# A change to a kernel

A Trainium2 kernel in Tile for eight cores. Each change is traced through the code before it is run; then its result is given, and at the end why.

## The inputs

From the reference program:

~~~python
D_MODEL = 1024
BATCH = 1
SEQ = 1024
DEPTH = 2
DEC_BATCH = 1
DEC_SEQ = 1024
PAST_LEN = 128
HEAD_DIM = 64
A_HEADS = 8
B_HEADS = 8
B_KV_HEADS = 2
A_WIDTH = A_HEADS * HEAD_DIM
B_WIDTH = B_HEADS * HEAD_DIM
B_KV_WIDTH = B_KV_HEADS * HEAD_DIM
MIX_WIDTH = A_WIDTH + B_WIDTH
ATTN_IN = 3 * A_WIDTH + B_WIDTH + 2 * B_KV_WIDTH + MIX_WIDTH
DILATED_PATTERNS = ((128, 1), (512, 4), (2048, 16))
ROPE_THETA = 500000.0
ROPE_DIM = HEAD_DIM // 4
AXIAL_THETA = 10000.0
GRID_W = 64
Q_BLOCK = 128
POOL_WINDOWS = (2, 4, 8, 16)
POOL_GROUPS = 4
POOL_WIDTH = D_MODEL
POOL_GROUP_DIM = POOL_WIDTH // POOL_GROUPS
NORM_EPS = 1e-6
NEG_INF = -1e30
kernel_name = 'hybrid_dilated_axial_pool_encoder'
_drawn_inputs = setup_float32
def setup_float32(seed: int = 0) -> dict:
    key = jax.random.key(0)
    ks = jax.random.split(key, 20)
    n_attn = (DEPTH + 1) // 2
    n_pool = DEPTH // 2
    f32 = jnp.float32
    nrm = lambda k, shp: jax.random.normal(k, shp, f32)
    return {
        'x_prompt': nrm(ks[0], (BATCH, SEQ, D_MODEL)),
        'x_sample': nrm(ks[1], (DEC_BATCH, DEC_SEQ, D_MODEL)),
        'c_prompt': nrm(ks[2], (BATCH, D_MODEL)),
        'c_sample': nrm(ks[3], (DEC_BATCH, D_MODEL)),
        'ada_w': nrm(ks[4], (DEPTH, D_MODEL, 3 * D_MODEL)) * (0.3 * D_MODEL ** -0.5),
        'ada_b': nrm(ks[5], (DEPTH, 3 * D_MODEL)) * 0.01,
        'pre_norm': 1.0 + 0.05 * nrm(ks[6], (DEPTH, D_MODEL)),
        'post_norm': 1.0 + 0.05 * nrm(ks[7], (DEPTH, D_MODEL)),
        'attn_w_in': nrm(ks[8], (n_attn, D_MODEL, ATTN_IN)) * D_MODEL ** -0.5,
        'attn_q_norm': 1.0 + 0.05 * nrm(ks[9], (n_attn, HEAD_DIM)),
        'attn_k_norm': 1.0 + 0.05 * nrm(ks[10], (n_attn, HEAD_DIM)),
        'attn_w_out': nrm(ks[11], (n_attn, MIX_WIDTH, D_MODEL)) * MIX_WIDTH ** -0.5,
        'pool_w_in': nrm(ks[12], (n_pool, D_MODEL, 2 * POOL_WIDTH)) * D_MODEL ** -0.5,
        'pool_w_grp': nrm(ks[13], (n_pool, POOL_GROUPS, POOL_GROUP_DIM, POOL_GROUP_DIM)) * POOL_GROUP_DIM ** -0.5,
        'pool_scale': 1.0 + 0.1 * nrm(ks[14], (n_pool, POOL_WIDTH)),
        'pool_w_out': nrm(ks[15], (n_pool, POOL_WIDTH, D_MODEL)) * POOL_WIDTH ** -0.5,
    }
def setup_float32(seed=0):
    import zlib
    import numpy as np
    out = dict(_drawn_inputs(seed))
    spreads = {}
    factors = {'ada_b': 3.244,
     'pre_norm': 3.012,
     'post_norm': 4.116,
     'attn_q_norm': 8.0,
     'attn_k_norm': 8.0,
     'pool_scale': 3.119}
    for name, (base, spread) in spreads.items():
        noise = np.random.default_rng([zlib.crc32(name.encode()), seed]).standard_normal(out[name].shape)
        drawn = base * np.exp(spread * noise) if base else spread * noise
        out[name] = __import__('jax').numpy.asarray(drawn.astype(out[name].dtype))
    for name, factor in factors.items():
        out[name] = (out[name] * factor).astype(out[name].dtype)
    return out
def setup_inputs():
    return {k: jnp.asarray(v).astype(jnp.bfloat16) for k, v in setup_float32(0).items()}
~~~

## The kernel

This version passes the check below.

~~~python
import contextlib
import numpy as np
import concourse.bass as bass
from concourse import mybir
from concourse.replica_groups import get_cc_xor_peer_info
F32 = mybir.dt.float32
BF = mybir.dt.bfloat16
H16 = mybir.dt.float16
ACT = mybir.ActivationFunctionType
ALU = mybir.AluOpType
AX = mybir.AxisListType
ET = mybir.EngineType
GROUPS = [list(range(8))]
MESH = ("core_a", "core_b", "hbm")
NT = 144
LNEXP = "natural_log_exp_and_others"
def input_shard_spec():
    return {"ada_w": (None, None, MESH), "ada_b": (None, MESH)}
def _bf(a):
    import ml_dtypes
    return np.ascontiguousarray(a.astype(ml_dtypes.bfloat16))
def _h(a):
    return np.ascontiguousarray(a.astype(np.float16))
def _tables():
    t = np.arange(1024, dtype=np.float64)
    T = {}
    inv = 500000.0 ** (-np.arange(0, 16, 2) / 16.0)
    ang = t[None, :] * inv[:, None]
    c = np.ones((64, 1024))
    s = np.zeros((64, 1024))
    c[0:8] = np.cos(ang)
    c[8:16] = np.cos(ang)
    s[0:8] = np.sin(ang)
    s[8:16] = -np.sin(ang)
    pa = np.zeros((128, 128))
    for h in (0, 64):
        for i in range(8):
            pa[h + i + 8, h + i] = 1
            pa[h + i, h + i + 8] = 1
    T["cA"] = _h(np.concatenate([c, c]))
    T["sA"] = _h(np.concatenate([s, s]))
    inv = 10000.0 ** (-np.arange(0, 32, 2) / 32.0)
    row = np.floor(t / 64)
    col = t % 64
    c = np.zeros((64, 1024))
    s = np.zeros((64, 1024))
    pb = np.zeros((64, 64))
    for o, pos in ((0, row), (32, col)):
        ang = pos[None, :] * inv[:, None]
        c[o:o + 16] = np.cos(ang)
        c[o + 16:o + 32] = np.cos(ang)
        s[o:o + 16] = -np.sin(ang)
        s[o + 16:o + 32] = np.sin(ang)
        for i in range(16):
            pb[o + i + 16, o + i] = 1
            pb[o + i, o + i + 16] = 1
    T["cB"] = _h(np.concatenate([c, c]))
    T["sB"] = _h(np.concatenate([s, s]))
    e64 = np.eye(64)
    z = np.zeros((64, 64))
    pbd = np.block([[pb, z], [z, pb]])
    dup_i = np.zeros((128, 128))
    dup_i[0:64] = np.concatenate([e64, e64], 1)
    dup_p = np.zeros((128, 128))
    dup_p[0:64] = np.concatenate([pb, pb], 1)
    on = np.kron(np.eye(2), np.ones((64, 64))) / 64.0
    ond = np.zeros((128, 128))
    ond[0:64] = 1 / 64.0
    ident = np.eye(128)
    onesH = np.zeros((128, 64))
    onesH[:, 0:16] = 1
    onesH[:, 48:64] = 1
    T["mh"] = _h(np.concatenate([ident, pa, pbd, dup_i, dup_p, on, ond, np.ones((128, 128)), onesH], 1))
    T["mb"] = _bf(np.concatenate([ident, ident * (-1.0 / 64)], 1))
    p = np.arange(128)[:, None]
    cc = np.arange(256)[None, :]
    nat = (cc - p >= 0) & (cc - p <= 128)
    NEG = -60000.0
    mult = []
    for b in range(2):
        d = 128 * b + p - cc
        mult.append((np.abs(d) <= 64).astype(int) + (d % 4 == 0))
    mult = np.stack(mult, 1)
    lg = np.where(mult == 0, NEG, np.where(mult == 2, np.log(2.0), 0.0))
    mx = np.where(mult == 0, NEG, 0.0)
    nm = np.where(nat, 0.0, NEG)
    T["mk"] = _h(np.concatenate([nm, lg.reshape(128, 512), mx.reshape(128, 512)], 1))
    pc = np.zeros((8, 128, 530))
    for r in range(8):
        tt = 128 * r + np.arange(128)
        for g, w in enumerate((1, 2, 4, 8)):
            cnt = np.clip(tt + w, 0, 1024) - np.clip(tt - w, 0, 1024)
            pc[r, :, 128 * g:128 * g + 128] = 1.0 / cnt
        m = np.ones(16)
        if r == 0:
            m[0:8] = 0
        if r == 7:
            m[8:16] = 0
        pc[r, :, 512:528] = m
        pc[r, :, 528] = 1.0 - r // 4
        pc[r, :, 529] = r // 4
    T["pc"] = _h(pc)
    return T
def kernel(tc, ins, outs):
    nc = tc.nc
    T = {k: nc.inline_tensor(v, name="tb_" + k) for k, v in _tables().items()}
    es = contextlib.ExitStack()
    with es:
        es.enter_context(nc.allow_non_contiguous_dma("small vectors"))
        es.enter_context(nc.allow_low_precision("fp16/bf16 operands"))
        es.enter_context(tc.manual_schedule(engines={ET.PE, ET.Activation, ET.DVE, ET.SP}))
        _body(tc, nc, T, ins, outs, es)
def _body(tc, nc, T, ins, outs, es):
    W = es.enter_context(tc.sbuf_pool(name="w", bufs=1))
    PS = es.enter_context(tc.psum_pool(name="ps", bufs=1))
    E = es.enter_context(tc.sbuf_pool(name="early", bufs=1))
    S1 = es.enter_context(tc.sbuf_pool(name="scr", bufs=2))
    mm, act, vec = nc.tensor.matmul, nc.scalar.activation, nc.vector
    def po(name):
        return [PS.tile([128, 512], F32, name=f"{name}_{hf}", tag="o", bufs=4) for hf in range(2)]
    def pst(name, shape=(128, 512), dt=F32):
        return PS.tile(list(shape), dt, name=name, tag="st", bufs=2)
    def pmx(name, shape=(128, 512), dt=F32):
        return PS.tile(list(shape), dt, name=name, tag="mx", bufs=2)
    QB, KV, QA, KA, VA, GA, GB = range(7)
    cT = W.tile([128, 2, 8], BF, name="cT")
    for q, k in enumerate(("c_prompt", "c_sample")):
        nc.sync.dma_start(out=cT[:, q, :], in_=ins[k][0].rearrange("(p k) -> p k", k=8))
    adaw = [E.tile([128, 8, 384], BF, name="adaw0", tag="big3"), W.tile([128, 8, 384], BF, name="adaw1", tag="aw")]
    nc.sync.dma_start(out=adaw[0][:], in_=ins["ada_w"][0].rearrange("(p k) n -> p k n", k=8))
    mh = W.tile([128, 8 * 128 + 64], H16, name="mh")
    mb = W.tile([128, 256], BF, name="mb")
    xb = E.tile([128, 8, 1024], BF, name="xb", tag="big0")
    win = W.tile([128, 8, 7, 128], BF, name="win")
    wsrc = ins["attn_w_in"][0].rearrange("(k p) n -> p k n", p=128)
    x0 = [W.tile([128, 1024], BF, name=f"x0_{s}") for s in range(2)]
    rope = W.tile([128, 4, 1024], H16, name="rope")
    adab = W.tile([128, 2, 3], BF, name="adab")
    vecs = W.tile([128, 5, 8], BF, name="vecs")
    gn = W.tile([128, 2], BF, name="gn")
    pc = W.tile([128, 530], H16, name="pc")
    VEC = (("pre_norm", 0), ("pre_norm", 1), ("post_norm", 0), ("post_norm", 1), ("pool_scale", 0))
    def lvec(eng, i):
        k, l = VEC[i]
        eng.dma_start(out=vecs[:, i, :], in_=ins[k][l].rearrange("(k p) -> p k", p=128))
    nc.scalar.dma_start(out=adab[:, 0, :], in_=ins["ada_b"][0].rearrange("(c p) -> p c", p=128))
    nc.scalar.dma_start(out=mh[:, 0:128], in_=T["mh"][:, 0:128])
    for arm in tc.SwitchCoreId([ET.SP], n=128):
        r = arm.logical % 8
        src = (ins["x_prompt"] if r < 4 else ins["x_sample"])[0].rearrange("(i p) n -> p i n", p=128)
        for q in range(4):
            nc.sync.dma_start(out=xb[:, 2 * q:2 * q + 2, :], in_=src[:, 2 * q:2 * q + 2, :])
        nc.sync.dma_start(out=pc[:, 512:530], in_=T["pc"][r, :, 512:530])
    lvec(nc.sync, 0)
    ident = mh[:, 0:128]
    permA, permB = mh[:, 128:256], mh[:, 256:384]
    onesB, ones = mh[:, 640:768], mh[:, 896:1024]
    identb, nident = mb[:, 0:128], mb[:, 128:256]
    small = W.tile([128, 64], F32, name="small")
    mhalf = small[:, 0:8]
    nc.gpsimd.memset(small[:, 0:8], -0.5)
    epst = small[:, 8:9]
    vec.memset(epst, 1e-6)
    A = es2 = None
    es2 = contextlib.ExitStack()
    A = es2.enter_context(tc.sbuf_pool(name="attn", bufs=1))
    S2 = es2.enter_context(tc.sbuf_pool(name="scr2", bufs=2))
    SP_ = es2.enter_context(tc.sbuf_pool(name="p", bufs=4))
    late = []
    def aug(nm, val, eng):
        t = A.tile([128, 1024], H16, name=nm)
        def f():
            eng.memset(t[64:128, :], 0.0)
            if val:
                eng.memset(t[64:65, :], val)
        if eng is vec:
            f()
        else:
            late.append(f)
        return t
    kBa = aug("kBa", 64.0, vec)
    qBa = [aug(f"qBa{h}", 0.0, vec) for h in range(2)]
    kAa = [aug(f"kAa{h}", 64.0, nc.gpsimd) for h in range(2)]
    qAa = [aug(f"qAa{h}", 0.0, nc.gpsimd) for h in range(2)]
    mzB = A.tile([128, 2, 8, 65], BF, name="mzB")
    nc.gpsimd.memset(mzB[:], 0.0)
    mzA = A.tile([128, 2, 16, 65], BF, name="mzA")
    mxp = A.tile([128, 2, 8, 2], F32, name="mxp")
    vnA = [A.tile([128, 8, 128], BF, name=f"vnA{h}") for h in range(2)]
    vcA = [A.tile([128, 8, 128], BF, name=f"vcA{h}") for h in range(2)]
    vB = [A.tile([128, 8, 128], BF, name=f"vB{h}") for h in range(2)]
    y = [A.tile([128, 8, 128], BF, name=f"y{g}") for g in range(2)]
    ya = [W.tile([128, 8, 128], BF, name=f"ya{g}") for g in range(2)]
    scs = W.tile([128, 2, 8], F32, name="scs")
    tnh = W.tile([128, 2, 8], F32, name="tnh")
    act(tnh[:], cT[:], ACT.Tanh, scale=0.5)
    nc.scalar.preload_act_table_set(LNEXP)
    vec.scalar_tensor_tensor(out=scs[:], in0=tnh[:], scalar=1.0, in1=cT[:], op0=ALU.add, op1=ALU.mult)
    scf = W.tile([128, 8, 2], H16, name="scf")
    vec.tensor_scalar(out=scf[:].rearrange("p k s -> p s k"), in0=scs[:], scalar1=0.5, scalar2=None, op0=ALU.mult)
    modl = [W.tile([128, 3, 2], F32, name=f"modl{l}") for l in range(2)]
    moda = [W.tile([128, 8, 3, 2], F32, name=f"moda{l}") for l in range(2)]
    def ada_mm(l, pm, ct):
        for k in range(8):
            mm(pm[:, ct, :], lhsT=adaw[l][:, k, 128 * ct:128 * ct + 128], rhs=scf[:, k, :], start=(k == 0), stop=(k == 7))
    def ada_send(l, pm):
        vec.tensor_tensor(out=modl[l][:], in0=pm[:], in1=adab[:, l, :].unsqueeze(2).to_broadcast([128, 3, 2]), op=ALU.add)
        if l == 0:
            vec.tensor_copy(win[:, 0:1, QB, 0:1].rearrange("p a b -> p (a b)"), modl[0][:, 0, 0:1])
        with tc.collective(replica_groups=GROUPS, shared_outs=[moda[l][:]], sems=1) as cc:
            inc = cc.remote_dma_broadcast_einops(moda[l][:], modl[l][:], remote_sem=cc.sems[0], repeat="R p c s -> S p R c s")
            cc.wait_inc(cc.sems[0], inc, acquire=[moda[l][:]])
    pm = pst("pm0", (128, 3, 2))
    for ct in range(3):
        ada_mm(0, pm, ct)
    ada_send(0, pm)
    for f in late:
        f()
    for arm in tc.SwitchCoreId([ET.SP], n=128):
        r = arm.logical % 8
        s, j = r // 4, r % 4
        def wl(ct, col, n=128, o=0):
            nc.sync.dma_start(out=win[:, :, ct, o:o + n], in_=wsrc[:, :, col:col + n])
        wl(QB, 1536 + 128 * j)
        wl(KV, 2048 + 64 * (j // 2), 64, 0)
        wl(KV, 2176 + 64 * (j // 2), 64, 64)
        nc.sync.dma_start(out=mh[:, 128:], in_=T["mh"][:, 128:])
        for o in (0, 64):
            nc.sync.dma_start(out=gn[o:o + 64, 0:1], in_=ins["attn_q_norm"][0].rearrange("(p o) -> p o", o=1))
        nc.sync.dma_start(out=gn[0:64, 1:2], in_=ins["attn_k_norm"][0].rearrange("(p o) -> p o", o=1))
        for i, k in enumerate(("cB", "sB")):
            nc.sync.dma_start(out=rope[:, i, :], in_=T[k][:])
        nc.sync.dma_start(out=mb[:], in_=T["mb"][:])
        wl(QA, 128 * j)
        wl(KA, 512 + 128 * j)
        for i, k in enumerate(("cA", "sA")):
            nc.sync.dma_start(out=rope[:, 2 + i, :], in_=T[k][:])
        wl(GB, 2304 + 512 + 128 * j)
        nc.sync.dma_start(out=adab[:, 1, :], in_=ins["ada_b"][1].rearrange("(c p) -> p c", p=128))
        nc.sync.dma_start(out=adaw[1][:], in_=ins["ada_w"][1].rearrange("(p k) n -> p k n", k=8))
        wl(VA, 1024 + 128 * j)
        wl(GA, 2304 + 128 * j)
        for q, xx in enumerate((ins["x_prompt"], ins["x_sample"])):
            nc.sync.dma_start(out=x0[q][:], in_=xx[0, 128 * r:128 * r + 128, :])
    for arm in tc.SwitchCoreId([ET.SP], n=128):
        nc.sync.dma_start(out=pc[:, 0:512], in_=T["pc"][arm.logical % 8, :, 0:512])
    mk = W.tile([128, 1280], H16, name="mk")
    nc.sync.dma_start(out=mk[:], in_=T["mk"][:])
    for i in range(1, 5):
        lvec(nc.sync, i)
    ssx = W.tile([128, 8], F32, name="ssx")
    rsx = W.tile([128, 8], F32, name="rsx")
    xn = E.tile([128, 8, 1024], H16, name="xn", tag="big1")
    hT = E.tile([128, 8, 1024], H16, name="hT", tag="big3")
    ph = [[PS.tile([128, 2, 512], H16, name=f"ph{hf}{kk}", tag=("o", ("st", "mx")[kk % 2])[hf], bufs=(4, 2)[hf]) for kk in range(4)] for hf in range(2)]
    def x_stats(q):
        i = 2 * q
        scr = S1.tile([128, 1024], BF, name="scr")
        act(scr[:], xb[:, i, :], ACT.Square, accum_out=ssx[:, i:i + 1])
        scr = S1.tile([128, 1024], BF, name="scr")
        vec.tensor_tensor_reduce(out=scr[:], in0=xb[:, i + 1, :], in1=xb[:, i + 1, :], op0=ALU.mult, op1=ALU.add, scale=1.0, scalar=0.0, accum_out=ssx[:, i + 1:i + 2])
        sl = slice(i, i + 2)
        act(rsx[:, sl], ssx[:, sl], ACT.Ln, scale=1.0 / 1024, bias=epst)
        act(rsx[:, sl], rsx[:, sl], ACT.Exp, scale=-0.5)
    def x_n(i):
        if i == 7:
            act(xn[:, i, :], xb[:, i, :], ACT.Copy, scale=rsx[:, i:i + 1])
        else:
            (nc.gpsimd if i in (1, 3) else vec).tensor_scalar(out=xn[:, i, :], in0=xb[:, i, :], scalar1=rsx[:, i:i + 1], scalar2=None, op0=ALU.mult)
    def x_tr(i):
        c = 128 * (i % 4)
        for k in range(8):
            nc.tensor.transpose(ph[i // 4][k // 2][:, k % 2, c:c + 128], xn[:, i, 128 * k:128 * k + 128], ident)
    a0 = W.tile([128, 8], F32, name="a0")
    m0v = moda[0][:].rearrange("p r c s -> p (r c) s")
    selF = W.tile([128, 2], F32, name="selF")
    gs = W.tile([128, 2], F32, name="gs")
    pk = W.tile([128, 4, 8], F32, name="pk")
    def pick_mod():
        vec.tensor_scalar(out=pk[:, 0:2, :], in0=m0v[:, 0:16, 0].rearrange("p (a k) -> p a k", a=2), scalar1=selF[:, 0:1], scalar2=None, op0=ALU.mult)
        vec.scalar_tensor_tensor(out=pk[:, 2:4, :], in0=m0v[:, 0:16, 1].rearrange("p (a k) -> p a k", a=2), scalar=selF[:, 1:2], in1=pk[:, 0:2, :], op0=ALU.mult, op1=ALU.add)
        vec.scalar_tensor_tensor(out=a0[:], in0=pk[:, 3, :], scalar=1.0, in1=vecs[:, 0, :], op0=ALU.add, op1=ALU.mult)
    sh0 = pk[:, 2, :]
    KORD = (0, 2, 1, 3, 4, 6, 5, 7)
    def h_half(hf, ks=KORD):
        sl = slice(512 * hf, 512 * hf + 512)
        for k in ks:
            src = ph[hf][k // 2][:, k % 2, :]
            if k % 4 < 2 or k == 7:
                vec.tensor_scalar(out=hT[:, k, sl], in0=src, scalar1=a0[:, k:k + 1], scalar2=sh0[:, k:k + 1], op0=ALU.mult, op1=ALU.add)
            else:
                act(hT[:, k, sl], src, ACT.Identity, scale=a0[:, k:k + 1], bias=sh0[:, k:k + 1])
    def proj_half(o, ct, hf):
        for k in KORD:
            mm(o[hf][:], lhsT=win[:, k, ct, :], rhs=hT[:, k, 512 * hf:512 * hf + 512], start=(k == KORD[0]), stop=(k == KORD[-1]))
    x_stats(0)
    x_stats(1)
    x_n(0)
    x_n(1)
    x_stats(2)
    x_n(2)
    x_n(3)
    x_stats(3)
    for i in (4, 5, 6, 7):
        x_n(i)
    for i in (0, 2, 1, 4, 5, 3, 6, 7):
        x_tr(i)
    vec.tensor_copy(selF[:], pc[:, 528:530])
    pick_mod()
    nc.gpsimd.memset(mzA[:], 0.0)
    for h in range(2):
        o1 = 64 * (1 - h)
        for t in (vB[h], vnA[h], vcA[h]):
            nc.gpsimd.memset(t[:, :, o1:o1 + 64], 1.0)
    hal = [W.tile([128, 2, 64], H16, name=f"hal{q}") for q in range(2)]
    for q in range(2):
        nc.gpsimd.memset(hal[q][:], 0.0)
    eb = [W.tile([128, 2, 64], H16, name=f"eb{q}") for q in range(2)]
    h_half(0)
    oqb, okv = po("pjQB"), po("pjKV")
    proj_half(oqb, QB, 0)
    h_half(1)
    vec.tensor_scalar(out=gs[:, 0:1], in0=gn[:, 0:1], scalar1=0.125, scalar2=None, op0=ALU.mult)
    vec.tensor_copy(gs[0:64, 1:2], gn[0:64, 1:2])
    proj_half(okv, KV, 0)
    pwsrc = ins["pool_w_in"][0].rearrange("(k p) n -> p k n", p=128)
    sqt = {nm: S1.tile([128, 1024], BF, name="sq" + nm, tag="scr") for nm in "qk"}
    rst = {nm: A.tile([128, 1024], H16, name="rs" + nm) for nm in "qk"}
    qg = A.tile([128, 1024], H16, name="qg", tag="base", bufs=2)
    kg = A.tile([128, 1024], H16, name="kg", tag="base", bufs=2)
    vTB = A.tile([128, 1024], BF, name="vTB")
    rt = {}
    def b_evac(nm, o, np_, hf):
        sl = slice(512 * hf, 512 * hf + 512)
        if nm == "q":
            vec.tensor_scalar(out=qg[:, sl], in0=o[hf][:], scalar1=gs[:, 0:1], scalar2=None, op0=ALU.mult)
        elif hf:
            vec.tensor_scalar(out=kg[0:64, sl], in0=o[hf][0:64, :], scalar1=gs[0:64, 1:2], scalar2=None, op0=ALU.mult)
        else:
            act(kg[0:64, sl], o[hf][0:64, :], ACT.Copy, scale=gs[0:64, 1:2])
        act(sqt[nm][0:np_, sl], o[hf][0:np_, :], ACT.Square)
        rt[nm, hf] = t2 = S2.tile([128, 512], H16, name="rt2", tag="rt2", bufs=3)
        nc.gpsimd.tensor_tensor(out=t2[0:np_, :], in0=(qg if nm == "q" else kg)[0:np_, sl], in1=rope[0:np_, 0, sl], op=ALU.mult)
    def b_mm(nm, np_, hf):
        sl = slice(512 * hf, 512 * hf + 512)
        pq = pmx(f"pq{nm}{hf}")
        mm(pq[0:np_, :], lhsT=onesB[0:np_, 0:np_], rhs=sqt[nm][0:np_, sl], start=True, stop=True)
        pp = pst(f"pp{nm}{hf}")
        base = qg if nm == "q" else kg
        mm(pp[0:np_, :], lhsT=permB[0:np_, 0:np_], rhs=base[0:np_, sl], start=True, stop=True)
        ln = S2.tile([128, 512], F32, name="ln", tag="f5", bufs=4)
        act(ln[0:np_, :], pq[0:np_, :], ACT.Ln, bias=epst[0:np_, :])
        act(rst[nm][0:np_, sl], ln[0:np_, :], ACT.Exp, scale=-0.5)
        t2 = rt[nm, hf]
        t1 = S2.tile([128, 512], H16, name="rt1")
        vec.tensor_tensor(out=t1[0:np_, :], in0=pp[0:np_, :], in1=rope[0:np_, 1, sl], op=ALU.mult)
        t3 = S2.tile([128, 512], H16, name="rt3")
        vec.tensor_tensor(out=t3[0:np_, :], in0=t1[0:np_, :], in1=t2[0:np_, :], op=ALU.add)
        for h, o in enumerate(qBa if nm == "q" else [kBa]):
            hs = slice(64 * h, 64 * h + 64)
            vec.tensor_tensor(out=o[0:64, sl], in0=t3[hs, :], in1=rst[nm][hs, sl], op=ALU.mult)
    b_evac("q", oqb, 128, 0)
    b_evac("k", okv, 64, 0)
    proj_half(oqb, QB, 1)
    b_mm("q", 128, 0)
    b_evac("q", oqb, 128, 1)
    proj_half(okv, KV, 1)
    b_evac("k", okv, 64, 1)
    b_mm("k", 64, 0)
    def smaxB(h, i, kh):
        ss = pmx(f"sb{h}{i}{kh}")
        mm(ss[:], lhsT=qBa[h][:, 128 * i:128 * i + 128], rhs=kBa[:, 512 * kh:512 * kh + 512], start=True, stop=True)
        vec.tensor_reduce(out=mxp[:, h, i, kh:kh + 1], in_=ss[:], axis=AX.X, op=ALU.max)
    def rowB(h):
        vec.tensor_tensor(out=mzB[:, h, :, 64], in0=mxp[:, h, :, 0], in1=mxp[:, h, :, 1], op=ALU.max)
        for hf in range(2):
            pr = pmx(f"prB{h}{hf}")
            for c in range(4):
                mm(pr[0:65, 128 * c:128 * c + 128], lhsT=mzB[:, h, 4 * hf + c, :], rhs=nident, start=True, stop=True)
            (nc.scalar.copy, vec.tensor_copy)[hf](qBa[h][64:65, 512 * hf:512 * hf + 512], pr[64:65, :])
    class Bg:
        def __init__(self):
            self.q, self.late = [], []
        def add(self, f):
            self.q.append(f)
        def at(self, d, f):
            self.late.append([d, f])
        def step(self, n=1):
            for _ in range(n):
                for e in list(self.late):
                    e[0] -= 1
                    if e[0] < 0:
                        self.late.remove(e)
                        e[1]()
                if self.q:
                    self.q.pop(0)()
        def drain(self):
            while self.q or self.late:
                self.step()
    bg = Bg()
    def add_proj(ct, nm, evac):
        cell = {}
        def piece(hf, k):
            def f():
                if "o" not in cell:
                    cell["o"] = po("pj" + nm)
                o = cell["o"]
                mm(o[hf][:], lhsT=win[:, k, ct, :], rhs=hT[:, k, 512 * hf:512 * hf + 512], start=(k == 0), stop=(k == 7))
                if k == 7:
                    evac(o, hf)
            return f
        for hf in range(2):
            for k in range(8):
                bg.add(piece(hf, k))
    def evacA(nm, augs, scale):
        base = A.tile([128, 1024], H16, name=nm + "0", tag="base", bufs=2)
        def f(o, hf):
            sl = slice(512 * hf, 512 * hf + 512)
            if scale == 1.0:
                nc.scalar.copy(base[:, sl], o[hf][:])
            else:
                nc.scalar.mul(base[:, sl], o[hf][:], scale)
            t1 = S2.tile([128, 512], H16, name="rt1")
            bg.at(2, lambda: vec.tensor_tensor(out=t1[:], in0=base[:, sl], in1=rope[:, 3, sl], op=ALU.mult))
            t2 = S2.tile([128, 512], H16, name="rt2", tag="rt2", bufs=3)
            nc.gpsimd.tensor_tensor(out=t2[:], in0=base[:, sl], in1=rope[:, 2, sl], op=ALU.mult)
            cell = {}
            def r1():
                cell["pp"] = pp = pst(f"pp{nm}{hf}")
                mm(pp[:], lhsT=permA, rhs=t1[:], start=True, stop=False)
                mm(pp[:], lhsT=ident, rhs=t2[:], start=False, stop=True)
            def r2():
                for h in range(2):
                    nc.scalar.copy(augs[h][0:64, sl], cell["pp"][64 * h:64 * h + 64, :])
            bg.at(8, r1)
            bg.at(9, r2)
        return f
    sg = [None, None]
    def evac_gate(g, nm):
        sg[g] = A.tile([128, 1024], BF, name="sg" + nm)
        th = S1.tile([128, 1024], BF, name="th", tag="scr")
        def f(o, hf):
            sl = slice(512 * hf, 512 * hf + 512)
            act(th[:, sl], o[hf][:], ACT.Tanh, scale=0.5)
            bg.at(4, lambda: vec.scalar_tensor_tensor(out=sg[g][:, sl], in0=th[:, sl], scalar=1.0, in1=o[hf][:], op0=ALU.add, op1=ALU.mult))
        return f
    def normalise(o, h, g):
        vs, ds = slice(64 * h, 64 * h + 64), slice(64 * (1 - h), 64 * (1 - h) + 64)
        sls = [slice(512 * hf, 512 * hf + 512) for hf in range(2)]
        t = {}
        def ln(hf):
            t["l", hf] = S2.tile([128, 512], F32, name="lnd", tag="f5", bufs=4)
            act(t["l", hf][vs, :], o[hf][ds, :], ACT.Ln)
        def ex(hf):
            t["r", hf] = S2.tile([128, 512], BF, name="rd", tag="rd", bufs=2)
            act(t["r", hf][vs, :], t["l", hf][vs, :], ACT.Exp, scale=-1.0)
        def og(hf):
            t["g", hf] = S2.tile([128, 512], BF, name="rg", tag="rg", bufs=2)
            vec.scalar_tensor_tensor(out=t["g", hf][vs, :], in0=o[hf][vs, :], scalar=0.5, in1=sg[g][vs, sls[hf]], op0=ALU.mult, op1=ALU.mult)
        def fin_(hf):
            vec.tensor_tensor(out=y[g][vs, 4 * hf:4 * hf + 4, :].rearrange("p s t -> p (s t)"), in0=t["g", hf][vs, :], in1=t["r", hf][vs, :], op=ALU.mult)
        return [lambda: (ln(0), og(1)), lambda: (ln(1), og(0)), lambda: (ex(0), fin_(0)), lambda: (ex(1), fin_(1))]
    def exchange(g):
        with tc.collective(replica_groups=GROUPS, shared_outs=[ya[g][:]], sems=1) as cc:
            inc = cc.remote_dma_broadcast_einops(ya[g][:], y[g][:], remote_sem=cc.sems[0], rearrange="R p S t -> S p R t")
            cc.wait_inc(cc.sems[0], inc, acquire=[ya[g][:]])
    def attnB(h, o):
        pend = None
        for k in range(8):
            for hf in range(2):
                st = pst(f"stB{h}{k}{hf}")
                mm(st[:], lhsT=kBa[:, 128 * k:128 * k + 128], rhs=qBa[h][:, 512 * hf:512 * hf + 512], start=True, stop=True)
                p = SP_.tile([128, 512], BF, name="pB")
                act(p[:], st[:], ACT.Exp)
                yield
                if pend:
                    pend()
                def pend(p=p, k=k, hf=hf):
                    mm(o[hf][:], lhsT=vB[h][:, k, :], rhs=p[:], start=(k == 0), stop=(k == 7))
        yield
        pend()
    maskN = mk[:, 0:256]
    maskL = mk[:, 256:768].rearrange("p (b c) -> p b c", b=2)
    maskX = mk[:, 768:1280].rearrange("p (b c) -> p b c", b=2)
    qc = [qAa[h][:].rearrange("p (t r) -> p r t", r=4) for h in range(2)]
    kc = [kAa[h][:].rearrange("p (t r) -> p r t", r=4) for h in range(2)]
    def nat_range(i):
        lo = max(128 * i - 64, 0)
        hi = min(128 * i + 192, 1024)
        return lo, hi, lo - (128 * i - 64)
    def smaxA(h, u):
        ss = pmx(f"sa{u}{h}", (128, 2, 256))
        todo = []
        for q in range(2):
            idx = 2 * u + q
            if idx < 8:
                lo, hi, o = nat_range(idx)
                n = hi - lo
                l, rr, msk = qAa[h][:, 128 * idx:128 * idx + 128], kAa[h][:, lo:hi], maskN[:, o:o + n]
            else:
                r, b = (idx - 8) // 2, (idx - 8) % 2
                n = 256
                l, rr, msk = qc[h][:, r, 128 * b:128 * b + 128], kc[h][:, r, :], maskX[:, b, :]
            mm(ss[:, q, 0:n], lhsT=l, rhs=rr, start=True, stop=True)
            todo.append((q, n, msk, idx))
        for q, n, msk, idx in todo:
            sc = S2.tile([128, 256], BF, name="sascr")
            vec.tensor_tensor_reduce(out=sc[:, 0:n], in0=ss[:, q, 0:n], in1=msk, op0=ALU.add, op1=ALU.max,
                                     scale=1.0, scalar=-1e30, accum_out=mzA[:, h, idx, 64:65])
    def rowA(h, hf):
        sl = slice(512 * hf, 512 * hf + 512)
        pn = pmx(f"prN{h}{hf}")
        for c in range(4):
            mm(pn[0:65, 128 * c:128 * c + 128], lhsT=mzA[:, h, 4 * hf + c, :], rhs=nident, start=True, stop=True)
        tn = S2.tile([65, 512], F32, name="tn", tag="f5", bufs=4)
        nc.scalar.copy(tn[64:65, :], pn[64:65, :])
        pq = pmx(f"prC{h}{hf}", (128, 128, 4))
        for r in range(4):
            mm(pq[0:65, :, r], lhsT=mzA[:, h, 8 + 2 * r + hf, :], rhs=nident, start=True, stop=True)
        vec.tensor_tensor(out=qAa[h][64:65, sl], in0=tn[64:65, :], in1=pq[64:65].rearrange("p a b -> p (a b)"), op=ALU.min)
    def attnA(h, o):
        oc = [o[hf][:].rearrange("p (t r) -> p r t", r=4) for hf in range(2)]
        first = [True, True]
        def pv(ob, lhsT, rhs, bank):
            mm(ob, lhsT=lhsT, rhs=rhs, start=first[bank], stop=True, skip_group_check=True)
            first[bank] = False
        pend = []
        for u in range(8):
            st = pst(f"stA{h}{u}", (128, 2, 256))
            for q in range(2):
                if u < 4:
                    i = 2 * u + q
                    lo, hi, c0 = nat_range(i)
                    n = hi - lo
                    mm(st[:, q, c0:c0 + n], lhsT=ident, rhs=maskN[:, c0:c0 + n], start=True, stop=False, skip_group_check=True)
                    mm(st[:, q, c0:c0 + n], lhsT=kAa[h][:, 128 * i:128 * i + 128], rhs=qAa[h][:, lo:hi], start=False, stop=True, skip_group_check=True)
                else:
                    r, b = u - 4, q
                    mm(st[:, q, :], lhsT=ident, rhs=maskL[:, b, :], start=True, stop=False, skip_group_check=True)
                    mm(st[:, q, :], lhsT=kc[h][:, r, 128 * b:128 * b + 128], rhs=qc[h][:, r, :], start=False, stop=True, skip_group_check=True)
            p = SP_.tile([128, 2, 256], BF, name="pB")
            lo_ = 64 if u == 0 else 0
            hi_ = 448 if u == 3 else 512
            pf, sf = p[:].rearrange("p a b -> p (a b)"), st[:].rearrange("p a b -> p (a b)")
            act(pf[:, lo_:hi_], sf[:, lo_:hi_], ACT.Exp)
            yield
            if len(pend) > 1:
                pend.pop(0)()
            def pvs(p=p, u=u):
                for q in range(2):
                    if u < 4:
                        i = 2 * u + q
                        lo, hi, c0 = nat_range(i)
                        for bank in range(2):
                            a, b = max(lo, 512 * bank), min(hi, 512 * bank + 512)
                            if a < b:
                                pv(o[bank][:, a - 512 * bank:b - 512 * bank], vnA[h][:, i, :], p[:, q, c0 + a - lo:c0 + b - lo], bank)
                    else:
                        r = u - 4
                        for bank in range(2):
                            pv(oc[bank][:, r, :], vcA[h][:, 2 * r + q, :], p[:, q, 128 * bank:128 * bank + 128], bank)
            pend.append(pvs)
        for f in pend:
            yield
            f()
    add_proj(QA, "QA", evacA("qa", qAa, 0.125))
    add_proj(KA, "KA", evacA("ka", kAa, 1.0))
    add_proj(GB, "GB", evac_gate(1, "b"))
    bg.step(6)
    b_mm("q", 128, 1)
    bg.step(2)
    b_mm("k", 64, 1)
    for hf in range(2):
        nc.scalar.copy(vTB[64:128, 512 * hf:512 * hf + 512], okv[hf][64:128, :])
    bg.step(4)
    pwout = E.tile([128, 8, 1024], BF, name="pwout", tag="big0")
    nc.sync.dma_start(out=pwout[:], in_=ins["pool_w_out"][0].rearrange("(k p) n -> p k n", p=128))
    pwinu = E.tile([128, 8, 1024], BF, name="pwinu", tag="big1")
    nc.sync.dma_start(out=pwinu[:], in_=pwsrc[:, :, 0:1024])
    pwing = E.tile([128, 8, 1024], BF, name="pwing", tag="big2")
    nc.sync.dma_start(out=pwing[:], in_=pwsrc[:, :, 1024:2048])
    order = [(i, 0) for i in range(4)] + [(i, 1) for i in range(4)] + [(i, kh) for i in range(4, 8) for kh in range(2)]
    for i, kh in order:
        smaxB(0, i, kh)
        bg.step(2)
    pvb = pst("pvb", (128, 8, 64), BF)
    for i in range(8):
        nc.tensor.transpose(pvb[:, i, :], vTB[64:128, 128 * i:128 * i + 128], identb[64:128, 64:128])
    rowB(0)
    for h in range(2):
        nc.scalar.copy(vB[h][:, :, 64 * h:64 * h + 64], pvb[:])
    pm1 = pst("pm1", (128, 3, 2))
    for ct in range(3):
        ada_mm(1, pm1, ct)
    ada_send(1, pm1)
    wgrp = W.tile([128, 4, 2, 256], BF, name="wgrp", tag="aw")
    nc.sync.dma_start(out=wgrp[:], in_=ins["pool_w_grp"][0].rearrange("g (k p) n -> p g k n", p=128))
    bg.drain()
    G = W.tile([128, 2, 2, 8], H16, name="G")
    a1 = W.tile([128, 2, 8], F32, name="a1")
    s1 = W.tile([128, 2, 8], F32, name="s1")
    psc = W.tile([128, 8], F32, name="psc")
    Gb = W.tile([128, 4, 1024], H16, name="Gb")
    DR = es.enter_context(tc.tile_pool(name="dram", bufs=1, space=bass.MemoryType.DRAM))
    def mod_vectors():
        mv = [moda[l][:].rearrange("p r c s -> p (r c) s") for l in range(2)]
        for s in range(2):
            for l in range(2):
                vec.tensor_tensor(out=G[:, l, s, :], in0=mv[l][:, 16:24, s], in1=vecs[:, 2 + l, :], op=ALU.mult)
            vec.tensor_copy(s1[:, s, :], mv[1][:, 0:8, s])
            vec.scalar_tensor_tensor(out=a1[:, s, :], in0=mv[1][:, 8:16, s], scalar=1.0, in1=vecs[:, 1, :], op0=ALU.add, op1=ALU.mult)
        vec.tensor_scalar(out=psc[:], in0=vecs[:, 4, :], scalar1=0.5, scalar2=None, op0=ALU.mult)
    def mod_rows():
        pg = pmx("pg", (32, 128), H16)
        nc.tensor.transpose(pg[:], G[:].rearrange("p l s k -> p (l s k)"), ident)
        gt = W.tile([32, 128], H16, name="gt")
        vec.tensor_copy(gt[:], pg[:])
        gd = DR.tile([32, 128], H16, name="gd")
        nc.sync.dma_start(out=gd[:], in_=gt[:])
        nc.sync.dma_start(out=Gb[:].rearrange("p q n -> p (q n)"), in_=gd[:].rearrange("q p -> (q p)").partition_broadcast(128))
    vTA = A.tile([128, 1024], BF, name="vTA")
    add_proj(VA, "VA", lambda o, hf: nc.scalar.copy(vTA[:, 512 * hf:512 * hf + 512], o[hf][:]))
    add_proj(GA, "GA", evac_gate(0, "a"))
    oB = [None, None]
    oB[0] = po("oB0")
    for n, _ in enumerate(attnB(0, oB[0])):
        if n < 16:
            smaxB(1, n // 2, n % 2)
        if n == 6:
            mod_vectors()
        if n == 8:
            mod_rows()
        bg.step(3)
        if n == 13:
            nc.scalar.preload_act_table_set(LNEXP)
    bg.drain()
    n0 = normalise(oB[0], 0, 1)
    wout = E.tile([128, 8, 1024], BF, name="wout", tag="big3")
    nc.sync.dma_start(out=wout[:], in_=ins["attn_w_out"][0].rearrange("(k p) n -> p k n", p=128))
    pvn = pst("pvn", (128, 8, 128), BF)
    for i in range(8):
        nc.tensor.transpose(pvn[:, i, :], vTA[:, 128 * i:128 * i + 128], identb)
    rowB(1)
    pvc = pst("pvc", (128, 8, 128), BF)
    vTAc = vTA[:].rearrange("p (t r) -> p r t", r=4)
    for r in range(4):
        for b in range(2):
            nc.tensor.transpose(pvc[:, 2 * r + b, :], vTAc[:, r, 128 * b:128 * b + 128], identb)
    for h in range(2):
        vec.tensor_copy(vnA[h][:, :, 64 * h:64 * h + 64], pvn[:, :, 64 * h:64 * h + 64])
    for h in range(2):
        vec.tensor_copy(vcA[h][:, :, 64 * h:64 * h + 64], pvc[:, :, 64 * h:64 * h + 64])
    oB[1] = po("oB1")
    for n, _ in enumerate(attnB(1, oB[1])):
        if n < 16:
            smaxA(n // 8, n % 8)
        if 1 <= n < 5:
            n0[n - 1]()
        if n == 9:
            rowA(0, 0)
        if n == 11:
            rowA(0, 1)
    oA = [po("oA0"), None]
    g0 = attnA(0, oA[0])
    n1 = normalise(oB[1], 1, 1)
    next(g0)
    rowA(1, 0)
    next(g0)
    rowA(1, 1)
    for f in n1:
        next(g0)
        f()
    exchange(1)
    next(g0)
    next(g0)
    oA[1] = po("oA1")
    g1 = attnA(1, oA[1])
    next(g1)
    next(g0, None)
    next(g1)
    for _ in g0:
        pass
    nA = normalise(oA[0], 0, 0)
    for n, _ in enumerate(g1):
        if n < 4:
            nA[n]()
    for f in normalise(oA[1], 1, 0):
        f()
    exchange(0)
    es2.close()
    S2 = es.enter_context(tc.sbuf_pool(name="scr3", bufs=2))
    R = es.enter_context(tc.sbuf_pool(name="rows", bufs=1))
    m0 = [po("m0_0"), [pmx(f"m0_1{hf}") for hf in range(2)]]
    def m0_half(g, s):
        for hf in range(2):
            for jj in range(4):
                mm(m0[s][hf][:], lhsT=ya[g][:, 4 * s + jj, :], rhs=wout[:, 4 * g + jj, 512 * hf:512 * hf + 512],
                   start=(g == 1 and jj == 0), stop=(g == 0 and jj == 3))
    for g in (1, 0):
        for s in range(2):
            m0_half(g, s)
    HALF = (slice(0, 512), slice(512, 1024))
    finr = {(s, hf, far): R.tile([128, 3 + far, 512], BF, name=f"fin{s}{hf}{far}") for s in range(2) for hf in range(2) for far in range(2)}
    cc = es.enter_context(tc.collective(replica_groups=GROUPS, shared_outs=[h[:] for h in hal] + [t[:] for t in finr.values()], sems=11))
    sm = W.tile([128, 4, 8], F32, name="sm")
    hT1 = [R.tile([128, 8, NT], H16, name=f"hT1_{s}") for s in range(2)]
    x1 = [R.tile([128, 1024], BF, name=f"x1_{s}") for s in range(2)]
    fo = [R.tile([128, 1024], BF, name=f"fo_{s}") for s in range(2)]
    mg = [R.tile([128, 512], F32, name=f"mg{s}") for s in range(2)]
    tt = [R.tile([128, 512], H16, name=f"tt{s}") for s in range(2)]
    dgt = [R.tile([128, 128], BF, name=f"dgt{s}") for s in range(2)]
    class Resid:
        def __init__(self, m, row, q, res, out):
            self.m, self.a, self.q, self.res, self.out, self.s = m, sm[:, row, :], q, res, out, row % 2
        def sq(self, hf):
            scr = S1.tile([128, 1024], BF, name="scr")
            act(scr[:, 0:512], self.m[hf][:], ACT.Square, scale=1.0 / 32, accum_out=self.a[:, hf:hf + 1])
            if hf == 0:
                self.eps()
        def sq2(self, hf):
            scr = S1.tile([128, 1024], BF, name="scr")
            act(scr[:, 0:512], self.out[:, HALF[hf]], ACT.Square, scale=1.0 / 32, accum_out=self.a[:, 4 + hf:5 + hf])
            if hf == 0:
                self.eps(4)
        def rs(self, o=0):
            d = self.a[:, o + 2:o + 3]
            act(d, self.a[:, o + 1:o + 2], ACT.Ln, bias=self.a[:, o + 3:o + 4])
            act(d, d, ACT.Exp, scale=-0.5)
        def eps(self, o=0):
            nc.gpsimd.tensor_scalar(out=self.a[:, o + 3:o + 4], in0=self.a[:, o:o + 1], scalar1=1e-6, scalar2=None, op0=ALU.add)
        def mg(self):
            vec.tensor_tensor(out=mg[self.s][:], in0=self.m[0][:], in1=Gb[:, self.q, 0:512], op=ALU.mult)
        def tt(self):
            act(tt[self.s][:], self.m[1][:], ACT.Copy, scale=self.a[:, 2:3])
        def x0(self):
            vec.scalar_tensor_tensor(out=self.out[:, HALF[0]], in0=mg[self.s][:], scalar=self.a[:, 2:3], in1=self.res[:, HALF[0]], op0=ALU.mult, op1=ALU.add)
        def x1(self):
            b = HALF[1]
            vec.tensor_tensor(out=self.out[:, b], in0=tt[self.s][:], in1=Gb[:, self.q, b], op=ALU.mult)
            vec.tensor_tensor(out=self.out[:, b], in0=self.out[:, b], in1=self.res[:, b], op=ALU.add)
        def dg(self):
            vec.tensor_scalar(out=dgt[self.s][:], in0=identb, scalar1=self.a[:, 6:7], scalar2=None, op0=ALU.mult)
    pt1 = {}
    def s_tr(t):
        pt1[t] = [(pst, pmx)[t](f"pt1{t}{e}", (128, 4, 128)) for e in range(2)]
        for k in range(8):
            mm(pt1[t][k % 2][:, k // 2, :], lhsT=x1[t][:, 128 * k:128 * k + 128], rhs=dgt[t][:], start=True, stop=True)
    def s_ev(t):
        for k in range(8):
            if k % 2:
                vec.tensor_scalar(out=hT1[t][:, k, 8:136], in0=pt1[t][1][:, k // 2, :], scalar1=a1[:, t, k:k + 1], scalar2=s1[:, t, k:k + 1], op0=ALU.mult, op1=ALU.add)
            else:
                act(hT1[t][:, k, 8:136], pt1[t][0][:, k // 2, :], ACT.Identity, scale=a1[:, t, k:k + 1], bias=s1[:, t, k:k + 1])
    def v8(ap):
        return ap.rearrange("p (k t) -> p k t", k=8)
    def s_edge(t):
        vec.tensor_copy(v8(eb[t][:, 0, :]), hT1[t][:, :, 8:16])
        vec.tensor_copy(v8(eb[t][:, 1, :]), hT1[t][:, :, 128:136])
    def halo(t):
        for arm in tc.SwitchCoreId([ET.Pool], n=128):
            r = arm.logical % 8
            n = 0
            for e, q in ((0, r - 1), (1, r + 1)):
                if 0 <= q < 8:
                    peer = get_cc_xor_peer_info(arm.logical, r ^ q)
                    cc.remote_dma(hal[t][:, 1 - e, :], eb[t][:, e, :], remote_sem=cc.sems[t], pid=peer.peer_pid,
                                  routing_id=peer.peer_routing_id, dma_engine_mask=peer.peer_dma_mask)
                    n += get_cc_xor_peer_info(arm.logical - r + q, r ^ q).peer_dma_mask.bit_count()
            cc.wait_inc(cc.sems[t], n, acquire=[hal[t][:]])
    def halo_copy(t):
        vec.tensor_copy(hT1[t][:, :, 0:8], v8(hal[t][:, 0, :]))
        vec.tensor_copy(hT1[t][:, :, 136:144], v8(hal[t][:, 1, :]))
    invc = pc[:, 0:512].rearrange("p (g t) -> p g t", g=4)
    sgp, u_, pl_, om_, y1_, m1_ = {}, {}, {}, {}, {}, {}
    og_ = {}
    def gate(s, cs):
        if s not in og_:
            og_[s] = po(f"og{s}")
        for c in cs:
            for k in range(8):
                mm(og_[s][c // 4][:, 128 * (c % 4):128 * (c % 4) + 128], lhsT=pwing[:, k, 128 * c:128 * c + 128], rhs=hT1[s][:, k, 8:136], start=(k == 0), stop=(k == 7))
    def gate_act(s):
        og = og_[s]
        th = S2.tile([128, 1024], BF, name="th")
        sgp[s] = R.tile([128, 8, 128], BF, name=f"sgp{s}")
        for hf in range(2):
            sl = slice(512 * hf, 512 * hf + 512)
            act(th[:, sl], og[hf][:], ACT.Tanh, scale=0.5)
            vec.scalar_tensor_tensor(out=sgp[s][:, 4 * hf:4 * hf + 4, :].rearrange("p a b -> p (a b)"), in0=th[:, sl], scalar=1.0, in1=og[hf][:], op0=ALU.add, op1=ALU.mult)
        nc.gpsimd.tensor_tensor(out=sgp[s][:], in0=sgp[s][:], in1=psc[:].unsqueeze(2).to_broadcast([128, 8, 128]), op=ALU.mult)
    for q in range(2):
        u_[q] = R.tile([128, 8, NT], H16, name=f"u{q}")
        pl_[q] = R.tile([128, 8, 128], H16, name=f"pl{q}")
        y1_[q] = R.tile([128, 8, 128], BF, name=f"y1{q}")
    def u_mm(s, g):
        pu = (pst, pmx)[g % 2](f"pu{s}{g}", (128, 2, NT))
        for c in range(2):
            for k in range(8):
                mm(pu[:, c, :], lhsT=pwinu[:, k, 256 * g + 128 * c:256 * g + 128 * c + 128], rhs=hT1[s][:, k, :], start=(k == 0), stop=(k == 7))
        nc.scalar.copy(u_[s][:, 2 * g:2 * g + 2, :], pu[:])
    def pool(s, g):
        c = slice(2 * g, 2 * g + 2)
        u = w = u_[s][:, c, :]
        for i, (lo, hi, d) in enumerate(((1, 144, 1), (2, 143, 2), (4, 141, 4), (8, 136, 8))[:g + 1]):
            n = S2.tile([128, 2, NT], H16, name=f"win{i}")
            h = d // 2
            a, b = (lo - 1, lo) if i == 0 else (lo - h, lo + h)
            vec.tensor_tensor(out=n[:, :, lo:hi], in0=w[:, :, a:a + hi - lo], in1=w[:, :, b:b + hi - lo], op=ALU.add)
            w = n
        pl = pl_[s][:, c, :]
        vec.tensor_tensor(out=pl, in0=w[:, :, 8:136], in1=invc[:, g:g + 1, :].to_broadcast([128, 2, 128]), op=ALU.mult)
        vec.tensor_tensor(out=pl, in0=pl, in1=u[:, :, 8:136], op=ALU.subtract)
    om_g = {}
    def grp(s, gs_):
        if s not in om_g:
            om_g[s] = po(f"om{s}")
        for g in gs_:
            for d in range(2):
                for c in range(2):
                    o = 256 * (g % 2) + 128 * d
                    mm(om_g[s][g // 2][:, o:o + 128], lhsT=wgrp[:, g, c, 128 * d:128 * d + 128], rhs=pl_[s][:, 2 * g + c, :], start=(c == 0), stop=(c == 1))
    def y1f(s, hf):
        sl = slice(4 * hf, 4 * hf + 4)
        vec.tensor_tensor(out=y1_[s][:, sl, :].rearrange("p a b -> p (a b)"), in0=om_g[s][hf][:],
                          in1=sgp[s][:, sl, :].rearrange("p a b -> p (a b)"), op=ALU.mult)
    def m1(s, qs, hfs=(0, 1)):
        if s not in m1_:
            m1_[s] = [pst("m1_1a"), pmx("m1_1b")] if s else po("m1_0")
        m = m1_[s]
        for q in qs:
            for hf in hfs:
                for kt in range(4 * q, 4 * q + 4):
                    mm(m[hf][:], lhsT=y1_[s][:, kt, :], rhs=pwout[:, kt, HALF[hf]], start=(kt == 4), stop=(kt == 3))
    def send(s, hf):
        for arm in tc.SwitchCoreId([ET.Pool], n=128):
            r = arm.logical % 8
            if r:
                far = int(r >= 4)
                peer = get_cc_xor_peer_info(arm.logical, r)
                cc.remote_dma(finr[s, hf, far][:, r - 4 * far - (1 - far), :], fo[s][:, HALF[hf]], remote_sem=cc.sems[2 + 4 * s + 2 * hf + far],
                              local_sem=cc.sems[10], pid=peer.peer_pid, routing_id=peer.peer_routing_id, dma_engine_mask=peer.peer_dma_mask)
            else:
                for far, ranks in enumerate((range(1, 4), range(4, 8))):
                    n = sum(get_cc_xor_peer_info(arm.logical + q, q).peer_dma_mask.bit_count() for q in ranks)
                    cc.wait_inc(cc.sems[2 + 4 * s + 2 * hf + far], n, acquire=[finr[s, hf, far][:]])
    def store(s):
        dst = outs[s][0].rearrange("(r p) n -> p r n", p=128)
        for arm in tc.SwitchCoreId([ET.SP], n=128):
            r = arm.logical % 8
            nc.sync.dma_start(out=dst[:, r, :], in_=fo[s][:])
            if r == 0:
                for hf in range(2):
                    for far in range(2):
                        nc.sync.dma_start(out=dst[:, 1 + 3 * far:4 + 4 * far, HALF[hf]], in_=finr[s, hf, far][:])
    def sent():
        for arm in tc.SwitchCoreId([ET.Pool], n=128):
            r = arm.logical % 8
            if r:
                n = 4 * get_cc_xor_peer_info(arm.logical, r).peer_dma_mask.bit_count()
                cc.wait_inc(cc.sems[10], n, acquire_for_writing=[fo[0][:], fo[1][:]], block_collective=True)
    def final(s):
        z = Resid(m1_[s], 2 + s, 2 + s, x1[s], fo[s])
        z.sq(0)
        z.mg()
        yield
        z.sq(1)
        z.rs()
        z.tt()
        z.x0()
        send(s, 0)
        yield
        z.x1()
        send(s, 1)
        store(s)
    P, S = (Resid(m0[t], t, t, (x0[0], x0[1])[t], x1[t]) for t in range(2))
    P.sq(0)
    P.mg()
    P.sq(1)
    P.rs()
    P.tt()
    P.x0()
    P.x1()
    S.sq(0)
    P.sq2(0)
    P.sq2(1)
    S.mg()
    P.rs(4)
    P.dg()
    s_tr(0)
    S.sq(1)
    s_ev(0)
    s_edge(0)
    halo(0)
    S.rs()
    S.tt()
    S.x0()
    S.x1()
    S.sq2(0)
    S.sq2(1)
    gate(0, range(5))
    S.rs(4)
    nc.scalar.preload_act_table_set("exp_and_others")
    S.dg()
    halo_copy(0)
    s_tr(1)
    s_ev(1)
    s_edge(1)
    halo(1)
    gate(0, range(5, 8))
    gate_act(0)
    for g in (3, 2):
        u_mm(0, g)
        pool(0, g)
    halo_copy(1)
    for g in (1, 0):
        u_mm(0, g)
        pool(0, g)
    gate(1, range(8))
    gate_act(1)
    nc.scalar.preload_act_table_set(LNEXP)
    grp(0, (3, 2, 1, 0))
    y1f(0, 1)
    y1f(0, 0)
    for g in (3, 2):
        u_mm(1, g)
        pool(1, g)
    m1(0, (1, 0))
    f0 = final(0)
    grp(1, (3, 2))
    next(f0)
    y1f(1, 1)
    next(f0)
    next(f0, None)
    u_mm(1, 1)
    pool(1, 1)
    u_mm(1, 0)
    pool(1, 0)
    m1(1, (1,), (0,))
    grp(1, (1, 0))
    y1f(1, 0)
    m1(1, (1,), (1,))
    m1(1, (0,))
    for _ in final(1):
        pass
    sent()
~~~

## The check

Each version is built for the chip and then run in the instruction-level simulator with its race detector on. The run must end, and the outputs must be finite and agree with the reference within bounds. A version can fail by a data race, a semaphore race, a deadlock, NaN or inf, wrong values, a read of memory that it has not written, or a refusal by the build. The simulator fills memory that was never written with NaN and refuses most reads of bytes that still belong to an earlier tile. Tile gives a tile its slot at its first write; tiles of one tag take their slots in the order in which the code first writes them, while other ready work may be reordered; a deadlock over slots is found when the kernel is built.

## Change 1, to the kernel above

~~~diff
--- before.py
+++ after.py
@@ -210,6 +210,21 @@
         with tc.collective(replica_groups=GROUPS, shared_outs=[moda[l][:]], sems=1) as cc:
             inc = cc.remote_dma_broadcast_einops(moda[l][:], modl[l][:], remote_sem=cc.sems[0], repeat="R p c s -> S p R c s")
             cc.wait_inc(cc.sems[0], inc, acquire=[moda[l][:]])
+    wt = W.tile([128, 512], H16, name="wt")
+    vec.memset(wt[:], 0.0)
+    ta, tb = pmx("ta"), pmx("tb")
+    for n in range(8):
+        mm(ta[:], lhsT=wt[:, 0:128], rhs=wt[:], start=True, stop=True)
+        mm(tb[:], lhsT=wt[:, 0:128], rhs=wt[:], start=True, stop=True)
+    for n in range(8):
+        mm(ta[:], lhsT=wt[0:64, 0:128], rhs=wt[0:64, :], start=True, stop=True)
+        mm(tb[:], lhsT=wt[64:128, 0:128], rhs=wt[64:128, :], start=True, stop=True)
+    for n in range(8):
+        mm(ta[0:64, :], lhsT=wt[:, 0:64], rhs=wt[:], start=True, stop=True)
+        mm(tb[64:128, :], lhsT=wt[:, 0:64], rhs=wt[:], start=True, stop=True)
+    for n in range(4):
+        mm(ta[:], lhsT=wt[:, 0:128], rhs=wt[:], start=True, stop=True)
+        mm(tb[:], lhsT=wt[0:64, 0:128], rhs=wt[0:64,:], start=True, stop=True)
     pm = pst("pm0", (128, 3, 2))
     for ct in range(3):
         ada_mm(0, pm, ct)
~~~

### Trace

1. The diff has one hunk, inside `_body`, between `ada_send` and `pm = pst("pm0", ...)`.
 - `wt = W.tile([128, 512], H16, name="wt")`: a new SBUF tile in pool W, 1024 bytes per partition.
 - `vec.memset(wt[:], 0.0)`: one new DVE write.
 - `ta, tb = pmx("ta"), pmx("tb")`: two fp32 [128,512] PSUM tiles under tag "mx", bufs=2.
 - Loop 1 (8 trips): full K=128, M=128 matmuls into ta and tb.
 - Loop 2 (8 trips): K=64, rows 0:64 into ta and rows 64:128 into tb.
 - Loop 3 (8 trips): K=128, M=64, into ta[0:64] and tb[64:128].
 - Loop 4 (4 trips): full matmul into ta, K=64 rows 0:64 into tb.
 - Nothing is removed, and no explicit semaphore or collective changes.

2. Names. Does `wt`, `ta`, `tb` or the loop variable `n` hide something read later? `wl(ct, col, n=128, o=0)`, `halo`, `smaxA` and `pool` bind their own `n`. The closures in `late` read `t`, `val` and `eng`. Later top-level uses of `n` are loop targets, set anew. No printed line reads an older `wt`, `ta` or `tb`, and no other W tile has the default tag "wt". The names are free.

3. First reads of `wt`. The memset covers [128,512] whole. Every later operand is inside it: `wt[:, 0:128]`, `wt[0:64, 0:128]`, `wt[64:128, 0:128]`, `wt[:, 0:64]`, and moving slices of 512 columns. The first matmul reads what DVE wrote, a RAW dependency through one tile, for which Tile emits the semaphore. No unwritten byte is read, and 0*0 is finite.

4. DVE order. The memset stands after `vec.tensor_scalar(out=scf[:]...)`, which depends on `tnh` and so on the `cT` DMAs. None of these depends on PE. PE therefore waits for DVE and DVE waits for ACT and SP, with no path back. The following DVE instruction is `ada_send`'s `vec.tensor_tensor(out=modl[l][:], in0=pm[:], ...)`, which needs pm0, which PE writes after the new matmuls. Those need only `wt`, already issued earlier on DVE. There is no cycle.

5. PSUM slots. Tags: "o" 4 banks, "st" 2, "mx" 2, together the 8 banks. ta is 512*4 = 2048 bytes, one bank; tb likewise. Which "mx" tiles come before? None: `pm0` is "st". So ta takes slot 0 and tb slot 1 at loop 1, trip 0. The next "mx" first writes are `ph[1][1]` and `ph[1][3]`, written in `x_tr` for i≥4 (`ph[i // 4][k // 2]`, tag `("st","mx")[kk % 2]`).

6. Can `ph[1][1]` wait for ever on a release of ta, which is never read? A release depends on all accessors, and ta's accessors are 28 PE matmuls, all earlier in PE's order than `x_tr(4)`. They need only `wt`. The release of tb is the same. Both come, so the build has no slot cycle here. `x_tr` transposes then overwrite the banks, and no partial sum of ta is carried.

7. Operand legality, loop by loop.
 - Loop 1: stationary 128x128, moving 128x512 fp16, output 512 fp32 columns, exactly one bank.
 - Loop 2: lhsT and rhs both start at partition 0 for ta, both at 64 for tb; contraction lengths agree at 64, output M=128.
 - Loop 3: M=64, outputs at partitions 0:64 and 64:128. The Trainium skill, on TensorE, takes the row tile from the operands' SBUF start and the column tile from the output's PSUM start, at 0/32/64/96. Row 0 with column 64 fits.
 - Loop 4: the tb operands both start at 0.
 How the builder picks the tile position is not printed; each call passes the matching start partitions from which it can follow.

8. Concurrent TensorE writes. Does a pair of different row tiles hit one bank? The skill's PSUM page warns that different row tiles may not access one bank at the same time, and that software must order them. In loop 2, trip 0: ta by rows 0:64 into bank a, tb by rows 64:128 into bank b. Trip 1, row tile 0 again into a, row tile 64 again into b. Trip 7 is the same. The two row tiles may overlap in time, but each stays in its own bank.

9. Transitions between loops.
 - Loop 1 to 2: tb's last writer uses all rows, and the next uses rows 64:128, sharing sub-arrays with it.
 - Loop 2 to 3: tb's last is rows 64:128; then come ta (all rows, columns 0:64) and tb (all rows, columns 64:128). The last shares rows 64:128 and columns 64:128 with its predecessor in that bank.
 - Loop 3, trip n: ta and tb are different column tiles, in different banks, which is even looser than the permitted same-bank case.
 - Loop 3 to 4: tb moves from all rows to rows 0:64, and a full-array ta matmul stands between them. Within loop 4 a full matmul into ta separates every pair of tb writes.
 - The tb writers of rows 64:128 (loop 2) and rows 0:64 (loop 4) never stand beside one another: all of loop 3 lies between, with full-K matmuls.
 The skill also states that MATMULs start and complete in program order. No bank collision among TensorE writes follows.

10. Other engines on these banks. No ACT or DVE instruction reads or writes ta or tb. ACT and DVE first touch "mx" banks in `h_half(1)`, on ph tiles, ordered after the transposes that write them. No PE-against-reader conflict is added.

11. Accumulate bits. All new matmuls carry `start=True, stop=True`, so each overwrites. Loop 3's start on ta[0:64] clears bits in quadrants 0 and 1 of bank a only; no group is open there. The next use is a transpose, which overwrites. Later "mx" groups such as `pq` begin with `start=True`, and m0's with `start=(g == 1 and jj == 0)`. No stale sum leaks.

12. Space. A rough total of the attention phase in KiB per partition: W about 53, E 4*16 = 64, S1 4, A about 52, S2 20, p 4, about 197 of roughly 208. One more KiB leaves about 10. The late phase (R about 63.5, scr3 8.5) is smaller. It fits.

13. Neighbouring PE work: `ada_mm(0, pm, ct)` reads `adaw[0]` and `scf` into the "st" bank, an unchanged dependency. `ada_send(0, pm)` only starts later; its wait on `cc.sems[0]` counts the same increments. No wait gains a second source.

14. Weighing. The block computes zeros that nothing reads, and looks like a warm-up of the PE clock that leaves the kernel's results intact. The riskiest new access is tb's write from row tile 0:64 in loop 4, after row tile 64:128 wrote the same bank in loop 2. It is closed by loop 3's `mm(tb[64:128, :], lhsT=wt[:, 0:64], ...)` with full K, and by the full `mm(ta[:], ...)` before each loop-4 tb write. A remaining doubt is a builder check on the half-array positions, which the code does not show. The forecast is a pass.

Verdict before the run: it passes the check (chance of passing: 91 in 100).

### Result

The version failed with a data race.

~~~text
concourse.bass_interp.WorkerRaceCondition: Worker process crashed during simulation: 1 (exit code 1), 2 (exit code 1), 3 (exit code 1), 4 (exit code 1), 5 (exit code 1), 6 (exit code 1), 7 (exit code 1), 8 (exit code 1)
Worker 1 raised bass_rust.PsumBankConflict: PSUM bank conflict (core 0): PE WRITE(tb_820) and the earlier PE WRITE(tb_820) both use PSUM bank 1, partitions 0-31, and nothing orders them: the earlier instruction is PE instruction #64 and engine PE is only synchronized with PE instructions through #0. PSUM collision: two Tensor Engine matmuls from different row tiles (stationary operands at SBUF partitions 64 and 0, tiling mode 64x128) write the same PSUM bank quadrant (partitions 0-127 and 0-127) without ordering. The PE array runs different row tiles of one tiling mode concurrently; on trn2 th [cut]
Prior Instruction I-852 :  PE Matmult out=[dt.float32@tb_820_set:[[512, 128], [1, 512]]] in=[dt.float16@wt_817_set+32768:[[512, 64], [1, 512]], dt.float16@wt_817_set+32768:[[512, 64], [1, 128]]] start_tensor_calc=True stop_tensor_calc=True tile_size=(64, 128) tile_position=(64, 0) ldweights=False  layer=timed_kernel
Current Instruction I-870 :  PE Matmult out=[dt.float32@tb_820_set:[[512, 128], [1, 512]]] in=[dt.float16@wt_817_set:[[512, 64], [1, 512]], dt.float16@wt_817_set:[[512, 64], [1, 128]]] start_tensor_calc=True stop_tensor_calc=True tile_size=(64, 128) tile_position=(0, 0) ldweights=False  layer=timed_kernel
Prior Instruction Traceback:
File "kernel.py", line 112, in kernel
_body(tc, nc, T, ins, outs, es)
File "kernel.py", line 221, in _body
mm(tb[:], lhsT=wt[64:128, 0:128], rhs=wt[64:128, :], start=True, stop=True)
~~~

## Trying a fix

The message, cut after "on trn2 th", names two PE writes of tb in mode 64x128 that nothing orders. I-852 is loop 2's last tb matmul, on `wt[64:128, ...]`, tile position (64, 0). Sixteen matmuls of loop 3 and one full ta matmul later, I-870 is loop 4's first tb matmul, on `wt[0:64, ...]`, position (0, 0), in the same bank 1. Steps 9 and 14 took the matmuls between as a barrier; the detector does not count them as one, and PE has waited on PE no further than #0. Loop 4's tb line set it off. A repair can give the 64x128 matmuls of one bank one row tile, or order them. Moving loop 4's tb operands to 64:128 suffices; ta has only row tile 0, so no other line needs it.

~~~diff
--- before.py
+++ after.py
@@ -225,5 +225,5 @@
     for n in range(4):
         mm(ta[:], lhsT=wt[:, 0:128], rhs=wt[:], start=True, stop=True)
-        mm(tb[:], lhsT=wt[0:64, 0:128], rhs=wt[0:64,:], start=True, stop=True)
+        mm(tb[:], lhsT=wt[64:128, 0:128], rhs=wt[64:128, :], start=True, stop=True)
     pm = pst("pm0", (128, 3, 2))
     for ct in range(3):
~~~

Every 64x128 write of tb now comes from row tile 64, and every one of ta from row tile 0, so no bank sees both. The patched line has the form of loop 2's, which ran before the failure. Counts and space stay as they were. The remaining risk is a later user of these two banks: the `ph` transposes come first and use all rows, and their readers order PE before any half-row matmul reaches an "mx" bank. Chance of passing: 93 in 100.

The patched version passed the check.

The run confirms that using one row tile of the 64x128 mode per bank, without any wait, satisfies the check; the patched version was not run on a chip. It cures the fault at its source and adds no order. It gives up only loop 4's choice of rows 0:64 for tb, whose matmuls keep their size and place. Moving loop 2's tb operands to rows 0:64 would also leave tb one row tile, but then both of loop 2's matmuls would use the same rows.

## Why change 1 failed

The rule that decides comes from the message and the Trainium skill's PSUM page: different row tiles of one tiling mode must not write one bank and quadrant unless something orders them, and matmuls queued between them are not counted as ordering. Before the change these matmuls did not exist, and the "mx" banks were first written by the `ph` transposes, which use all rows.

Harm on a chip is unclear. MATMULs start and complete in program order, and 17 stand between, so overlap looks unlikely; the PSUM page still leaves the ordering of row tiles to software.

The trace in hindsight. Step 9 went wrong; what step 8 says of loop 2 is true, but it looks at no other loop. Step 9 found the exact pair and dismissed it: "The tb writers of rows 64:128 (loop 2) and rows 0:64 (loop 4) never stand beside one another". It backed distance in the queue with in-order start and completion, although the warning that step 8 had cited puts the ordering on software. Nothing printed supplies that ordering: ta and tb have no reader among the four loops, so no wait on another engine falls between the two writes.

Listing the start partitions of the 64-row operands per bank would have shown it: ta gets them from 0 only, tb from 64 in loop 2 and 0 in loop 4. Step 14 repeats the error when it says that the loop 4 write "is closed by" the matmuls between. Its "remaining doubt", a builder check on half-array positions, was misplaced, since the build accepted them.

To carry over. When matmuls with partial contraction write one PSUM bank, list every row tile per tiling mode and quadrant up to the next real ordering, not only neighbouring pairs. Two different row tiles of one mode in one bank and quadrant need a real ordering; matmuls queued between them did not count for this checker.
